# A change to a kernel

A Trainium2 kernel in raw Bass. Each change is traced through the code before it is run; then its result is given, and at the end why.

## The inputs

From the reference program:

~~~python
D_MODEL = 1024
BATCH = 1
SEQ = 512
DEPTH = 1
GDN_HEADS = 4
GDN_HEAD_DIM = 128
GDN_WIDTH = GDN_HEADS * GDN_HEAD_DIM
CONV_WIDTH = 4
GDN_CHUNK = 64
DSA_HEADS = 4
DSA_HEAD_DIM = 128
DSA_WIDTH = DSA_HEADS * DSA_HEAD_DIM
Q_RANK = 256
KV_RANK = 256
IDX_HEADS = 16
IDX_DIM = 64
IDX_TOPK_MAX = 256
Q_BLOCK = 128
REL_BUCKETS = 32
REL_MAX_DIST = 1024
PEER_HEADS = 8
PEER_KEYS = 128
PEER_EXPERTS = PEER_KEYS * PEER_KEYS
PEER_KEY_DIM = 256
PEER_TOPK = 16
PEER_BLOCK = 128
MIX_WIDTH = GDN_WIDTH + DSA_WIDTH
IN_SPLIT_SIZES = (GDN_WIDTH, GDN_WIDTH, GDN_WIDTH, GDN_WIDTH, GDN_HEADS, GDN_HEADS,
                  Q_RANK, KV_RANK, IDX_DIM, IDX_HEADS)
IN_WIDTH = sum(IN_SPLIT_SIZES)
EPS = 1e-6
F32 = jnp.float32
kernel_name = "hybrid_gdn_dsa_peer_block"
_drawn_inputs = setup_inputs
def setup_inputs(seed: int = 0) -> dict:
    key = jax.random.key(seed)
    ks = jax.random.split(key, 24)
    nrm = lambda k, shape, s: jax.random.normal(k, shape, F32) * s
    gain = lambda k, shape: 1.0 + 0.02 * jax.random.normal(k, shape, F32)
    dt = jnp.exp(jax.random.uniform(ks[4], (DEPTH, GDN_HEADS), F32, math.log(1e-3), math.log(1e-1)))
    return {
        "x": nrm(ks[0], (BATCH, SEQ, D_MODEL), 1.0),
        "ln1_g": gain(ks[1], (DEPTH, D_MODEL)),
        "w_in": nrm(ks[2], (DEPTH, D_MODEL, IN_WIDTH), D_MODEL ** -0.5),
        "conv_w": nrm(ks[3], (DEPTH, CONV_WIDTH, 3 * GDN_WIDTH), CONV_WIDTH ** -0.5),
        "a_log": jnp.log(jax.random.uniform(ks[5], (DEPTH, GDN_HEADS), F32, 1.0, 16.0)),
        "dt_bias": dt + jnp.log(-jnp.expm1(-dt)),
        "gdn_norm_g": gain(ks[6], (DEPTH, GDN_HEAD_DIM)),
        "q_norm_g": gain(ks[7], (DEPTH, Q_RANK)),
        "kv_norm_g": gain(ks[8], (DEPTH, KV_RANK)),
        "w_q_up": nrm(ks[9], (DEPTH, Q_RANK, DSA_WIDTH), Q_RANK ** -0.5),
        "w_qidx_up": nrm(ks[10], (DEPTH, Q_RANK, IDX_HEADS * IDX_DIM), Q_RANK ** -0.5),
        "w_kv_up": nrm(ks[11], (DEPTH, KV_RANK, 2 * DSA_WIDTH), KV_RANK ** -0.5),
        "idx_ln_g": gain(ks[12], (DEPTH, IDX_DIM)),
        "idx_ln_b": nrm(ks[13], (DEPTH, IDX_DIM), 0.02),
        "w_out": nrm(ks[14], (DEPTH, MIX_WIDTH, D_MODEL), MIX_WIDTH ** -0.5),
        "ln2_g": gain(ks[15], (DEPTH, D_MODEL)),
        "peer_w_query": nrm(ks[16], (DEPTH, D_MODEL, PEER_HEADS * PEER_KEY_DIM), D_MODEL ** -0.5),
        "peer_sub_keys_1": nrm(ks[17], (DEPTH, PEER_HEADS, PEER_KEYS, PEER_KEY_DIM // 2), (PEER_KEY_DIM // 2) ** -0.5),
        "peer_sub_keys_2": nrm(ks[18], (DEPTH, PEER_HEADS, PEER_KEYS, PEER_KEY_DIM // 2), (PEER_KEY_DIM // 2) ** -0.5),
        "peer_u": nrm(ks[19], (DEPTH, PEER_EXPERTS, D_MODEL), D_MODEL ** -0.5),
        "peer_v": nrm(ks[20], (DEPTH, PEER_EXPERTS, D_MODEL), PEER_HEADS ** -0.5),
        "rel_bias": nrm(ks[21], (REL_BUCKETS, DSA_HEADS), 0.5),
        "final_g": gain(ks[22], (D_MODEL,)),
    }
def setup_inputs(seed=0):
    import zlib
    import numpy as np
    out = dict(_drawn_inputs(seed))
    spreads = {}
    factors = {'gdn_norm_g': 21.178,
     'q_norm_g': 3.041,
     'kv_norm_g': 5.239,
     'idx_ln_g': 3.426,
     'idx_ln_b': 3.719,
     'final_g': 7.969,
     'ln2_g': 7.972}
    for name, (base, spread) in spreads.items():
        noise = np.random.default_rng([zlib.crc32(name.encode()), seed]).standard_normal(out[name].shape)
        drawn = base * np.exp(spread * noise) if base else spread * noise
        out[name] = __import__('jax').numpy.asarray(drawn.astype(out[name].dtype))
    for name, factor in factors.items():
        out[name] = (out[name] * factor).astype(out[name].dtype)
    return out
~~~

## The kernel

This version passes the check below. Parts that the changes do not touch are left out, as marked.

~~~python
from contextlib import ExitStack
import math
import numpy as np
import concourse.bass as bass
from concourse import mybir
F32 = mybir.dt.float32
F32R = mybir.dt.float32r
U32 = mybir.dt.uint32
BF16 = mybir.dt.bfloat16
ACT = mybir.ActivationFunctionType
ALU = mybir.AluOpType
AX = mybir.AxisListType
P = 128
T = 512
NB = T // P
D = 1024
DC = D // P
# ... lines 18 to 23 left out
TOPK = 128
BUCKETS = 32
PH, PK, PTOP = 8, 128, 16
CH = 32
# ... lines 28 to 33 stand in the diff
Z0, CQ0, CKV0, KI0, AB0 = 12, 16, 18, 20, 21
NPROJ = 22
NEG = -1e30
TAKEN = -3.0e38
# ... lines 38 to 41 left out
V_LN1, V_LN2, V_FIN, V_CONV, V_GDN, V_QN, V_KVN, V_IG, V_IB, V_EPS, V_ALOG, V_DTB, V_QK, V_ROWS, V_N = (
# ... lines 43 to 80 left out
class Tables:
# ... lines 82 to 84 left out
        self.bank = [outer.enter_context(nc.psum_tensor(f"bank{i}", [P, T], F32)) for i in range(6)]
        self.pair = outer.enter_context(nc.psum_tensor("bank67", [P, 2 * T], F32))
# ... lines 87 to 89 left out
    def sem(self, name):
        self.held.append(self.nc.alloc_semaphore(name=name))
        return self.held[-1]
# ... lines 93 to 109 left out
def project_stage(t, tag, w_d, n, source, gain, hi, lo, dest, add=None, side=None, y=None, fetch=None, then=None):
    nc = t.nc
    loaded = [t.sem(f"{tag}_loaded{s}") for s in range(2)]
    w_high, w_low, summed, stored, high, low, low_odd = (
        t.sem(f"{tag}_{k}") for k in ("w_high", "w_low", "summed", "stored", "high", "low", "low_odd"))
    side = side(stored) if side else {}
    if fetch:
        arrived, tables_in = [t.sem(f"{tag}_arrived{c}") for c in range(DC // 2)], t.sem(f"{tag}_tables_in")
        norm_cols = slice(0, (C_ONES + 1) * P)
    plain = ((0, 1, n // 2), lambda u, s, k: None)
    if gain is not None:
        squared, added, rooted, inverted, normed = (
            t.sem(f"{tag}_{k}") for k in ("squared", "added", "rooted", "inverted", "normed"))
    with ExitStack() as ctx:
        raw = ctx.enter_context(nc.sbuf_tensor(f"{tag}_raw", [P, 2, D], F32))
# ... lines 125 to 132 left out
        with nc.Block() as block:
            @block.sync
            def _(sp):
                def load(u, k):
                    for s in range(2):
                        if k:
                            sp.wait_ge(w_low, 2 * u + s - 1)
                        sp.dma_start(raw[:, s, :], w_d[2 * u + s]).then_inc(loaded[s], 16)
# ... lines 141 to 154 left out
            def _(act):
                a = nc.scalar.activation
                cuts, other = side.get("scalar", plain)
                def w_split(u, s, first):
# ... lines 159 to 161 left out
                    a(whi[:, s, :], raw[:, s, :], ACT.Copy).then_inc(w_high, 1)
                def store(u, s):
                    if add is None:
                        act.wait_ge(summed, 2 * u + s + 1)
                        a(dest(2 * u + s), t.bank[s][:], ACT.Copy).then_inc(stored, 1)
                def pair(u, k):
# ... lines 168 to 172 left out
                    if k == 0:
# ... lines 174 to 181 left out
                        for c in range(DC):
                            if gain is not None:
                                act.wait_ge(normed, c + 1)
                            a(hi[:, c, :], y[:, c, :], ACT.Copy).then_inc(high, 1)
# ... lines 186 to 258 left out
def convolution(t, proj, conv, sq, root):
    nc = t.nc
    taps, silu, squared, sumsq, rooted, inverted, normed = (
        t.sem("conv_" + k) for k in ("taps", "silu", "squared", "sumsq", "rooted", "inverted", "normed"))
# ... lines 263 to 317 left out
def mixer_stage(t, proj, conv, mix, wqi, a_in):
    nc = t.nc
    s = {n: t.sem("gdn_" + n) for n in (
# ... lines 321 to 325 left out
    s.update({n: t.sem("dsa_" + n) for n in (
# ... lines 327 to 340 left out
    with ExitStack() as ctx:
        def sb(name, shape):
            return ctx.enter_context(nc.sbuf_tensor("gdn_" + name, shape, F32))
# ... lines 344 to 389 left out
        with nc.Block() as block:
            @block.sync
            def _(sp):
# ... lines 393 to 402 left out
                sp.wait_ge(s["dots"], 3 * IH)
                for h in range(H):
                    sp.dma_start(slid[:, h, :], bass.AP(a_in["strip"].tensor, h * W, [[1, P], [1, T]])).then_inc(s["slid"], 16)
# ... lines 406 to 418 left out
            def _(dve):
# ... lines 420 to 557 left out
                for n in range(NCH):
# ... lines 559 to 566 left out
                    for part in range(2):
                        if part:
                            dve.wait_ge(s["ds"], n + 1)
# ... lines 570 to 609 left out
            def _(act):
                a = nc.scalar.activation
                def take_up(n):
# ... lines 613 to 618 left out
                    a(dest, bank[:], ACT.Copy).then_inc(s["up_out"], 1)
                def rectify(q):
                    S = (of_block(q)[0] + 1) * P
                    act.wait_ge(s["dots"], q + 1)
# ... lines 623 to 649 left out
                def turn(h):
                    act.wait_ge(s["a_t"], h + 1)
                    a(at[:, h, :], t.bank[5][:], ACT.Copy).then_inc(s["at"], 1)
# ... lines 653 to 667 left out
                for level in range(1, LEVELS):
                    for h in range(H):
                        act.wait_ge(s["x"], H * (level - 1) + h + 1)
                        a(x_w[:, h, :], t.bank[h % 2][:], ACT.Copy).then_inc(s["xs"], 1)
# ... lines 672 to 674 left out
                for h in range(H):
                    act.wait_ge(s["uw_t"], h + 1)
                    a(x_w[:, h, :], t.bank[4 + h % 2][:], ACT.Copy).then_inc(s["w"], 1)
                for q in range(IH, IH + 4):
                    rectify(q)
                for n in range(NCH):
# ... lines 681 to 683 left out
                    else:
                        h = n - 4
                        act.wait_ge(s["flip"], h + 1)
                        a(bias[:, h, :], t.bank[7][:], ACT.Copy).then_inc(s["bias"], 1)
                    act.wait_ge(s["out"], n + 1)
                    a(qk[:, 0:H, n * CHUNK:(n + 1) * CHUNK],
                      t.bank[5][:, 0:H * CHUNK].rearrange("p (h c) -> p h c", h=H), ACT.Copy).then_inc(s["o_copy"], 1)
# ... lines 691 to 706 left out
                def exps(u):
# ... lines 708 to 711 left out
                    a(pr[:, u % 4, 0:S], lg[:, u % 4, 0:S], ACT.Exp, bias=peak[:, u % 4:u % 4 + 1],
                      accum_out=total[:, u % 4:u % 4 + 1]).then_inc(s["exp"], 1)
                def store(u):
                    b, h = units[u]
                    act.wait_ge(s["pv"], u + 1)
                    a(mix[:, H + h, b * P:(b + 1) * P], t.bank[6 + u % 2][:, 0:P], ACT.Copy).then_inc(s["mixed"], 1)
                exps(0)
                exps(1)
                for u, (b, h) in enumerate(units):
# ... lines 721 to 724 left out
                    a(prt[:, u % 4, 0:S], t.bank[4 + u % 2][:, 0:S], ACT.Copy).then_inc(s["turned"], 1)
# ... lines 726 to 731 left out
            def _(pe):
# ... lines 733 to 801 left out
                def index_dots(q):
# ... lines 803 to 817 left out
                    mm(bank[:, 0:S], up_idx[i // 2][rows, b * P:(b + 1) * P], keys_i[rows, 0:S],
                       start=True, stop=True).then_inc(s["dots"], 1)
# ... lines 820 to 886 left out
                for n in range(NCH):
# ... lines 888 to 900 left out
                    last.then_inc(s["ds"], 1)
# ... lines 902 to 954 left out
                for u, (b, h) in enumerate(units):
# ... lines 956 to 962 left out
                    last.then_inc(s["prob_t"], 1)
                    if u:
                        if u == 1:
# ... lines 966 to 989 stand in the diff
        act_s = sb("act", [P, 4, TD])
        u_hi, u_lo = sb("u_hi", [P, 2, D], F32R), sb("u_lo", [P, 2, D], F32R)
        size = 2 * PH * P
        keys, qb = (early[:, k * size:(k + 1) * size].rearrange("p (a b) -> p a b", b=P) for k in range(2))
        SLOTS = PH * PTOP
        halves = early[:, 2 * size:4 * size].bitcast(BF16)
        mask = halves[:, 0:SLOTS * PTOP].rearrange("p (n a) -> p n a", a=PTOP)
        prod = halves[:, SLOTS * PTOP:3 * SLOTS * PTOP].rearrange("p (s n a) -> p s n a", s=2, a=PTOP)
        val = sb("val", [P, 2, PH, PTOP])
        num = sb("num", [P, 2, PH, PTOP], U32)
        pos, top = sb("pos", [P, PH, PTOP], U32), sb("top", [P, PH, PTOP])
        soft = sb("soft", [P, PH, PTOP])
        work = sb("work", [P, 2, PK])
        cand, cwork = sb("cand", [P, PH, CANDS]), sb("cwork", [P, CANDS])
        num_f = sb("num_f", [P, 2, PH, PTOP])
        step1, second = sb("step1", [P, PH, 2, PTOP // 2], BF16), sb("second", [P, PH, PTOP], BF16)
        pos_two, col_two = sb("pos_two", [P, SLOTS, 2], BF16), sb("col_two", [P, SLOTS, 2], BF16)
# ... lines 1007 to 1015 stand in the diff
        piece = sb("piece", [P, 3, TD, 2], BF16)
        iota = sb("iota", [P, P], BF16)
# ... lines 1018 to 1024 stand in the diff
                for j in range(BODY):
                    step(0, i, j, i == 0)
            for j in range(BODY):
                step(1, 0, j, True)
            with eng.Fori(1, BODIES[1]) as i:
                for j in range(BODY):
                    step(1, i, j, False)
            for j in range(BODY):
                step(2, 0, j, True)
        def number(phase, i, j):
            return START[phase] + BODY * i + j
        def turn(phase, i, j):
            return START[phase] // 4 + BODY // 4 * i + j // 4
        def tokens(i):
            return slice(OWN * P, (OWN + 1) * P) if i == 0 else slice((i - 1) * P, i * P)
        def low_wait(eng, phase, i, j):
            if phase == 0:
                eng.wait_ge(u_low, number(phase, i, j) + 1)
            else:
                eng.wait_ge(u_low_late, number(phase, i, j) + 1 - START[1])
        with nc.Block() as block:
            @block.sync
            def _(sp):
                def load(e, par):
                    sp.dma_start(raw[:, par, :], u_d[e]).then_inc(ld_u[par], 16)
                def store(e, par):
                    sp.wait_ge(active, e + 1)
                    sp.dma_start(active_d[e], act_s[:, par, :]).then_inc(kept_a[par], 16)
                def four(i, late, base):
                    for par in range(4):
                        e = 4 * i + par
                        sp.wait_ge(u_low_late if late else u_low, e - 3 - base)
# ... lines 1057 to 1063 left out
                with sp.Fori(2, START[1] // 4 + 1) as i:
                    four(i, False, 0)
                with sp.Fori(START[1] // 4 + 1, N // 4) as i:
# ... lines 1067 to 1069 left out
                sp.dma_start(ahead["gate"][:, 0], gates_d[:, :, 0:8, :]).then_inc(ahead["g"][0], 16)
                for e in range(4):
                    sp.wait_ge(kept_a[e], 16)
                    sp.dma_start(ahead["act"][:, e, :], active_d[e]).then_inc(ahead["w"][e], 16)
                for e in range(4):
                    sp.wait_ge(u_low_late, N - START[1] - 3 + e)
                    sp.dma_start(raw[:, e, :], v_d[:, e, :]).then_inc(ahead["v"][e], 16)
# ... lines 1077 to 1079 left out
                for par in range(4):
                    sp.wait_ge(kept_a[par], 16 * (N // 4))
            @block.scalar
            def _(act):
                a = nc.scalar.activation
                def gelu(e, par, uses):
# ... lines 1086 to 1088 left out
                    a(act_s[:, par, :], t.bank[par % 2][:, 0:TD], ACT.Gelu).then_inc(active, 1)
                def send(i, j):
                    chunk, half = (j - 3) // 4, (j - 3) % 4
                    if half == 0:
                        act.wait_ge(s["moved"], 2 * (BODY * i + j + 1))
# ... lines 1094 to 1097 left out
                def move(i, j, head):
# ... lines 1099 to 1101 left out
                    for g in range(2):
                        act.wait_ge(s["placed"], 2 * at + g + 1)
                        col = j % 4 * TOK + 4 * g
                        a(table[:, chunk % 2, :, col:col + 4],
                          t.bank[2 + 2 * (j % 2) + g][:].rearrange("p (n e) -> p e n", n=4),
                          ACT.Copy).then_inc(s["moved"], 1)
# ... lines 1108 to 1110 left out
                def keep_slots(i, bank):
                    act.wait_ge(s["slots_t"], i)
                    cols = tokens(i)
                    for k in range(2):
                        a(slot[:, cols, k, :], bank[:, k * P:(k + 1) * P].unsqueeze(2).to_broadcast([P, P, 2]), ACT.Copy)
                    chosen = bank[:, 2 * P:3 * P]
                    a(piece[:, 0, cols, :], chosen.unsqueeze(2).to_broadcast([P, P, 2]), ACT.Copy)
                    a(gate[:, cols], chosen, ACT.Copy).then_inc(s["slots"], 1)
                def step(phase, i, j, head):
                    e = number(phase, i, j)
                    if phase == 0 and j == 0 and i:
                        act.wait_ge(s["scores"], PH * i)
                        a(qb, qy[:, :, tokens(i)], ACT.Copy).then_inc(s["picked"], 1)
                    act.wait_ge(ld_u[j % 4], 16 * (turn(phase, i, j) + 1))
# ... lines 1125 to 1127 left out
                    a(u_hi[:, j % 2, :], raw[:, j % 4, :], ACT.Copy).then_inc(u_high, 1)
                    if not fresh:
                        old = not (head and phase == 0 and j < 6)
                        gelu(e - 2, (j - 2) % 4, turn(phase, i, j - 2) if old else None)
# ... lines 1132 to 1139 left out
                    if phase == 1:
                        if j >= 2:
                            move(i, j - 2, head)
                        elif not head:
                            move(i - 1, BODY + j - 2, False)
                        if j >= 2 and not (head and j < 5):
                            send(i, j - 2)
                        elif j < 2 and not head:
                            send(i - 1, BODY + j - 2)
                    if phase == 2:
                        if j < 2:
                            move(BODIES[1] - 1, BODY + j - 2, False)
                        if 1 <= j < 3:
                            send(BODIES[1] - 1, BODY + j - 2)
# ... lines 1154 to 1173 stand in the diff
                pool.wait_ge(s["turned"], 1)
                gather(0)
# ... lines 1176 to 1182 stand in the diff
            @block.vector
            def _(dve):
                d = nc.vector
                links = [0]
# ... lines 1187 to 1190 left out
                def low(e, j):
                    dve.wait_ge(u_high, e + 1)
                    d.tensor_tensor(u_lo[:, j % 2, :], raw[:, j % 4, :], u_hi[:, j % 2, :].bitcast(F32),
                                    ALU.subtract).then_inc(u_low_late, 1)
# ... lines 1195 to 1203 stand in the diff
                    for h in range(PH):
                        u = PH * i + h
                        dve.wait_ge(s["scores"], u + 1)
                        sc = [t.bank[2 + h % 4][:, side * PK:(side + 1) * PK] for side in range(2)]
# ... lines 1208 to 1219 left out
                        if i:
                            early_dot(DOTS[0] * (i - 1) + h)
                            if h == 1:
                                finish(i - 1)
                def best_pairs(i):
                    for at, (a0, a1, wide) in zip(STARTS_OF, CAND_ROWS):
                        n = a1 - a0
                        last = d.tensor_tensor(
                            cand[:, :, at:at + n * wide].rearrange("p h (a b) -> p h a b", a=n),
                            val[:, 0, :, a0:a1].unsqueeze(3).to_broadcast([P, PH, n, wide]),
                            val[:, 1, :, 0:wide].unsqueeze(2).to_broadcast([P, PH, n, wide]), ALU.add)
                    link(last)
                    for h in range(PH):
                        link(d.max(top[:, h, 0:8], cand[:, h, :]))
                        d.max_index(pos[:, h, 0:8], top[:, h, 0:8], cand[:, h, :])
# ... lines 1235 to 1242 stand in the diff
                    link(d.tensor_tensor(ap[..., 0:width], ap[..., 0:width], ap[..., width:2 * width], ALU.add))
                def list_experts(i):
                    flat = lambda ap: ap.rearrange("p (k two) -> p k two", two=2).unsqueeze(1).to_broadcast(
                        [P, SLOTS, PTOP // 2, 2])
                    pairs_of = lambda ap: ap.unsqueeze(2).to_broadcast([P, SLOTS, PTOP // 2, 2])
                    per_head = lambda ap: ap.unsqueeze(2).to_broadcast([P, PH, PTOP, PTOP])
                    by_head = lambda ap: ap.rearrange("p (h k) a -> p h k a", h=PH)
                    d.tensor_copy(pos_two[:], pos[:].rearrange("p h k -> p (h k)").unsqueeze(2).to_broadcast([P, SLOTS, 2]))
# ... lines 1251 to 1255 left out
                    d.tensor_copy(step1[:, :, 0, 0:1], one[:, :, 0, 0:1])
                    link(d.tensor_tensor(mask.rearrange("p n (k two) -> p n k two", two=2), pairs_of(pos_two[:]),
                                         flat(rows[:, 0, :]), ALU.is_ge))
                    d.tensor_tensor(by_head(prod[:, 0]), by_head(mask),
# ... lines 1260 to 1268 stand in the diff
                    link(d.tensor_tensor(col_two[:], pos_two[:], out[:, 1, :].unsqueeze(2).to_broadcast([P, SLOTS, 2]),
# ... lines 1270 to 1279 stand in the diff
                def finish(i):
                    dve.wait_ge(s["exps"], i + 1)
                    link(d.tensor_reduce(total[:], soft[:], AX.X, ALU.add))
                    link(d.reciprocal(total[:], total[:]))
                    gates_out = out[:, 3, :] if i else gate_own[:]
                    d.tensor_tensor(gates_out.rearrange("p (h k) -> p h k", h=PH), soft[:],
                                    total[:].unsqueeze(2).to_broadcast([P, PH, PTOP]), ALU.mult).then_inc(s["chosen"], 1)
# ... lines 1287 to 1293 left out
                def hots(i, j, head):
                    at = BODY * i + j
                    if not (head and j < 2):
                        dve.wait_ge(s["placed"], 2 * (at - 1))
                    pairs_of = lambda ap, n: ap.unsqueeze(2).to_broadcast([P, n, P // 2, 2])
                    row = iota[:].rearrange("p (k two) -> p k two", two=2).unsqueeze(1).to_broadcast(
                        [P, 2 * TOK, P // 2, 2])
                    d.tensor_tensor(hot[:, j % 2].rearrange("p n s (k two) -> p (n s) k two", two=2), row,
                                    pairs_of(slot[:, bass.ds(at * TOK, TOK)].rearrange("p n s two -> p (n s) two"),
                                             2 * TOK), ALU.is_equal).then_inc(s["hots"], 1)
                    dve.wait_ge(s["hots"], at + 1)
                    for k in range(3):
                        last = d.tensor_tensor(
                            gated[:, j % 2, k].rearrange("p n (k two) -> p n k two", two=2),
                            hot[:, j % 2, :, 1, :].rearrange("p n (k two) -> p n k two", two=2),
                            pairs_of(piece[:, k, bass.ds(at * TOK, TOK), :], TOK), ALU.mult)
                    last.then_inc(s["hot"], 1)
                d.tensor_copy(iota[:], t.c(C_IOTA))
                link(d.tensor_copy(rows[:].rearrange("p a b -> p (a b)"), t.vec[:, V_ROWS:V_ROWS + 2 * PTOP]))
# ... lines 1313 to 1320 left out
                def step(phase, i, j, head):
# ... lines 1322 to 1328 left out
                    if phase == 1:
                        hots(i, j, head)
                    per = DOTS[phase]
                    for q in range(per * j // BODY, per * (j + 1) // BODY):
                        column = FIRST_DOT[phase] + per * i + q
                        landed = 16 * (FIRST_DOT[phase] // RING + per // RING * i + q // RING + 1)
                        take_dot(column, q % RING, landed)
                for j in range(BODY):
                    step(1, 0, j, True)
                with dve.Fori(1, BODIES[1]) as i:
                    for j in range(BODY):
                        step(1, i, j, False)
# ... lines 1341 to 1347 stand in the diff
                pe.wait_ge(keys_in, 16)
                def turn_slots(i, bank):
                    pe.wait_ge(s["chosen"], i + 1)
                    for k, row in enumerate((0, 2, 3)):
                        last = nc.tensor.transpose(bank[:, k * P:(k + 1) * P], out[:, row, :], t.c(C_ID))
                    last.then_inc(s["slots_t"], 1)
                def step(phase, i, j, head):
                    e = number(phase, i, j)
                    if phase == 0 and j < PH:
# ... lines 1357 to 1359 left out
                        if not (head and h < 4):
                            pe.wait_ge(s["taken"], PH * i + h - 3)
                        if i == 3 and h == 1:
                            pe.wait_ge(s["slots"], 1)
                        for side in range(2):
                            k = 2 * h + side
                            last = mm(t.bank[2 + h % 4][:, side * PK:(side + 1) * PK],
                                      qb[:, k, :] if i else qy[:, k, tokens(0)],
                                      keys[:, k, :], start=True, stop=True)
                        last.then_inc(s["scores"], 1)
                    if phase == 0 and head and j == 2:
                        for c in range(DC):
                            last = nc.tensor.transpose(h_tok[:, c * P:(c + 1) * P],
# ... lines 1373 to 1375 left out
                    if not (head and phase == 0 and j < 2):
                        pe.wait_ge(active, e - 1)
                    bank = t.bank[j % 2][:, 0:TD]
                    for c in range(DC):
                        cols = slice(c * P, (c + 1) * P)
                        mm(bank, u_hi[:, j % 2, cols], hi[:, c, 0:TD], start=c == 0, stop=False)
                        mm(bank, u_hi[:, j % 2, cols], lo[:, c, 0:TD], start=False, stop=False)
                        last = mm(bank, u_lo[:, j % 2, cols], hi[:, c, 0:TD], start=False, stop=c == DC - 1)
                    last.then_inc(first, 1)
                    if phase == 0 and i >= 2 and j == 9:
                        pe.wait_ge(s["taken"], PH * i + 6)
                        turn_slots(i - 1, t.bank[3])
                    if phase == 1 and head and j == 3:
                        pe.wait_ge(s["moved"], 3)
                        turn_slots(NB - 1, t.bank[4])
                        pe.wait_ge(s["slots"], NB - 1)
                    if phase == 1:
                        at = BODY * i + j
                        if head and j == 0:
                            pe.wait_ge(s["slots"], NB - 2)
                        pe.wait_ge(s["hot"], at + 1)
                        for g in range(2):
                            if not (head and j < 2):
                                pe.wait_ge(s["moved"], 2 * at + g - 3)
                            for n in range(4):
                                tok = 4 * g + n
                                for k in range(3):
                                    last = mm(t.bank[2 + 2 * (j % 2) + g][:, n * P:(n + 1) * P],
                                              hot[:, j % 2, tok, 0, :], gated[:, j % 2, k, tok, :],
                                              start=k == 0, stop=k == 2)
                            last.then_inc(s["placed"], 1)
                run(pe, step)
def value_stage(t, raw, v_d, gates_d, active_d, w_own, ahead):
    nc = t.nc
    N = PK
# ... lines 1411 to 1416 stand in the diff
        def sb(name, shape, dt=F32):
            return ctx.enter_context(nc.sbuf_tensor("va_" + name, shape, dt))
        v_hi, v_lo = sb("v_hi", [P, 2, D], F32R), sb("v_lo", [P, 2, D], F32R)
# ... lines 1420 to 1431 stand in the diff
                def eight(i, z, head):
                    u = 2 * i + z
                    if not (isinstance(i, int) and i == 0):
                        sp.wait_ge(gated, 8 * u - 8)
                    if not head:
                        sp.dma_start(gate[:, z], gates_d[:, :, bass.ds(8 * u, 8), :]).then_inc(ld_g[z], 16)
                    for k in range(4 if head else 0, 8):
                        e, j = 8 * u + k, k % 4
                        sp.wait_ge(v_low, e - 3)
                        sp.dma_start(raw[:, j, :], v_d[:, e, :]).then_inc(ld_v[j], 16)
                        sp.wait_ge(gated, e - 3)
                        sp.dma_start(act_s[:, j, :], active_d[e]).then_inc(ld_w[j], 16)
                run(sp, eight)
            @block.scalar
            def _(act):
                def eight(i, z, head):
                    u = 2 * i + z
                    for k in range(8):
                        e, j, par = 8 * u + k, k % 4, k % 2
                        act.wait_ge(ld_v[j], 16 * (2 * u + k // 4 + 1))
                        if not (head and k < 2):
                            act.wait_ge(second, e - 1)
# ... lines 1454 to 1465 stand in the diff
                    nc.vector.tensor_tensor(out, a, high.bitcast(F32), ALU.subtract).then_inc(done, 1)
                def eight(i, z, head):
                    u = 2 * i + z
                    dve.wait_ge(ld_g[z], 16 * (i + 1))
                    for k in range(8):
# ... lines 1471 to 1475 left out
                        chunks = [ap.rearrange("p (c n) -> p c n", n=CH) for ap in (w[:, par, :], act_s[:, j, :])]
                        nc.vector.tensor_tensor(chunks[0], chunks[1], gate[:, z, :, k, :], ALU.mult).then_inc(gated, 1)
                        dve.wait_ge(v_high, e + 1)
# ... lines 1479 to 1484 stand in the diff
                        nc.vector.scalar_tensor_tensor(own[:], ring[:, j, :], w_own[:, bass.ds(e, 1)], own[:],
# ... lines 1486 to 1492 stand in the diff
                def tile(e, j, start=False, stop=False):
                    pe.wait_ge(v_low, e + 1)
                    pe.wait_ge(w_low, e + 1)
                    for d in range(DC):
                        bank, cols = t.bank[d][:, 0:TD], slice(d * P, (d + 1) * P)
# ... lines 1498 to 1503 left out
                with pe.Fori(1, N // 2 - 1) as i:
                    tile(2 * i, 0)
                    tile(2 * i + 1, 1)
                tile(N - 2, 0)
                tile(N - 1, 1, stop=True)
                pe.wait_ge(added, N)
                for d in range(DC):
                    nc.tensor.transpose(t.bank[d][:, OWN * P:(OWN + 1) * P], own[:, d * P:(d + 1) * P], t.c(C_ID))
def final_stage(t, x, gain, out_d):
    nc = t.nc
    added, squared, summed, logged, inverted, normed, stored = (
        t.sem(f"final_{n}") for n in ("added", "squared", "summed", "logged", "inverted", "normed", "stored"))
    with ExitStack() as ctx:
        sq = ctx.enter_context(nc.sbuf_tensor("final_sq", [P, DC, T], F32))
        y = ctx.enter_context(nc.sbuf_tensor("final_y", [P, DC, T], F32))
        log = ctx.enter_context(nc.sbuf_tensor("final_log", [P, T], F32))
        inv = ctx.enter_context(nc.sbuf_tensor("final_inv", [P, T], F32))
        with nc.Block() as block:
# ... lines 1522 to 1528 left out
            def _(act):
# ... lines 1530 to 1534 left out
                a(log[:], t.bank[0][:], ACT.Ln, scale=1.0 / D, bias=t.vec[:, V_EPS:V_EPS + 1]).then_inc(logged, 1)
# ... lines 1536 to 1545 left out
            def _(dve):
                for c in range(DC):
                    nc.vector.tensor_tensor(x[:, c, :], x[:, c, :], t.bank[c][:], ALU.add).then_inc(added, 1)
                dve.wait_ge(added, DC)
                dve.wait_ge(inverted, 1)
# ... lines 1551 to 1561 stand in the diff
                out=ring[:, k % RING, :], out_offset=None, in_=v_rows,
                in_offset=bass.IndirectOffsetOnAxis(ap=eidx[:, k:k + 1], axis=0)).then_inc(rows_in[k % RING], 16)
# ... lines 1564 to 1569 stand in the diff
    with ExitStack() as outer:
        t = Tables(nc, outer)
        x = outer.enter_context(nc.sbuf_tensor("x_stream", [P, DC, T], F32))
        with ExitStack() as mixers:
            mix = mixers.enter_context(nc.sbuf_tensor("mix", [P, 2 * H, T], F32))
            with ExitStack() as inner:
                proj = inner.enter_context(nc.sbuf_tensor("proj", [P, NPROJ, PAD + T + 1], F32))
                wqi = inner.enter_context(nc.sbuf_tensor("w_qidx", [P, 2, IH * IDIM], F32))
                with ExitStack() as gdn:
                    conv = gdn.enter_context(nc.sbuf_tensor("conv", [P, QKV_T, T], F32))
                    zeroed = t.sem("pad_zeroed")
                    with nc.Block() as block:
                        @block.vector
                        def _(dve):
                            nc.vector.memset(proj[:, :, 0:PAD], 0.0).then_inc(zeroed, 1)
                    with ExitStack() as split:
                        hi = split.enter_context(nc.sbuf_tensor("h1_hi", [P, DC, T], F32R))
                        lo = split.enter_context(nc.sbuf_tensor("h1_lo", [P, DC, T], F32R))
                        h1 = split.enter_context(nc.sbuf_tensor("h1", [P, DC, T], F32))
                        conv_root = split.enter_context(nc.sbuf_tensor("conv_root", [P, 2, T], F32))
                        project_stage(t, "in", a["w_in"], NPROJ, x, V_LN1, hi, lo, lambda i: proj[:, i, PAD:PAD + T],
                                      side=convolution(t, proj, conv, h1, conv_root), y=h1, fetch=(a["x"], a["constants"], a["vectors"]))
                    mixer_stage(t, proj, conv, mix, wqi, a)
            with ExitStack() as split:
                hi = split.enter_context(nc.sbuf_tensor("mix_hi", [P, DC, T], F32R))
                lo = split.enter_context(nc.sbuf_tensor("mix_lo", [P, DC, T], F32R))
                project_stage(t, "out", a["w_out"], DC, mix, None, hi, lo, lambda i: x[:, i, :],
                              add=lambda i: x[:, i, :])
        t.free_semaphores()
        with ExitStack() as peer:
            eidx = peer.enter_context(nc.sbuf_tensor("own_experts", [P, PH * PTOP], U32))
            w_own = peer.enter_context(nc.sbuf_tensor("own_weights", [P, PH * PTOP], F32))
            hi = peer.enter_context(nc.sbuf_tensor("h2_hi", [P, DC, T], F32R))
            lo = peer.enter_context(nc.sbuf_tensor("h2_lo", [P, DC, T], F32R))
# ... lines 1604 to 1619 stand in the diff
    return np.ascontiguousarray(w.reshape(DC, P, n, P).transpose(2, 1, 0, 3)).reshape(n, P, D)
def layout(inputs):
    f = {k: np.asarray(v) for k, v in inputs.items()}
    w_in = f["w_in"][0]
# ... lines 1624 to 1626 left out
    cols = [w_in[:, 0:ab], w_in[:, rest:idx], w_in[:, idx:idx + IDIM], w_in[:, idx:idx + IDIM],
            w_in[:, ab:rest], w_in[:, idx + IDIM:], np.zeros((D, P - 2 * H - IH), np.float32)]
    vec = np.zeros((P, V_N), np.float32)
    vec[:, V_LN1:V_LN1 + DC] = f["ln1_g"][0].reshape(DC, P).T
    vec[:, V_LN2:V_LN2 + DC] = f["ln2_g"][0].reshape(DC, P).T
# ... lines 1632 to 1643 left out
    vec[:, V_ROWS:V_ROWS + 2 * PTOP] = row_tables()
    keys = np.stack([f["peer_sub_keys_1"][0], f["peer_sub_keys_2"][0]], axis=1)
    return {
        "x": np.ascontiguousarray(f["x"][0].T.reshape(DC, P, T).transpose(1, 0, 2)),
        "constants": constants(), "vectors": vec, "buckets": bucket_rows(),
        "w_in": tiles(np.concatenate(cols, axis=1), NPROJ),
# ... lines 1650 to 1654 left out
        "w_query": tiles(f["peer_w_query"][0], 2 * PH),
        "keys": np.ascontiguousarray(keys.reshape(2 * PH, PK, P).transpose(2, 0, 1)),
        "u": np.ascontiguousarray(f["peer_u"][0].reshape(PK, PK, DC, P).transpose(1, 3, 2, 0)).reshape(PK, P, D),
        "u_rows": f["peer_u"][0],
        "v": f["peer_v"][0].reshape(PK, PK, D),
    }
def kernel(**inputs):
# ... lines 1662 to 1668 left out
    a["active"] = nc.dram_tensor("active_scratch", (PK, P, TD), F32).ap()
    a["gates"] = nc.dram_tensor("gates_scratch", (P, TD // CH, PK, CH), F32).ap()
# ... lines 1671 to 1674 left out
~~~

## The check

Each version is built for the chip and then run in the instruction-level simulator with its race detector on. The run must end, and the outputs must be finite and agree with the reference within bounds. A version can fail by a data race, a semaphore race, a deadlock, NaN or inf, wrong values, a read of memory that it has not written, or a refusal by the build. The simulator fills memory that was never written with NaN and refuses most reads of bytes that still belong to an earlier tile.

## Change 1, to the kernel above

~~~diff
--- before.py
+++ after.py
@@ -28,6 +28,7 @@
 EPS = 1e-6
 PAD = CONV - 1
 OWN = NB - 1
+EARLY_DOTS = 104
 DENSE = NB - 1
 TD = DENSE * P
 QKV_T = 3 * H
@@ -966,24 +967,24 @@
                             pe.wait_ge(s["olog"], H)
                         values(u - 1)
                 values(len(units) - 1)
-def route_stage(t, qy, y, hi, lo, raw, early, u_d, u_rows, gates_d, active_d, v_d, eidx, w_own, ahead):
+def route_stage(t, qy, y, hi, lo, raw, early, u_d, gates_d, active_d, v_d, eidx, w_own, ahead):
     nc = t.nc
     N = PK
     BODY, BODIES = 16, (4, DENSE, 1)
     START = (0, 64, 112)
     TOK = 8
     RING = 4
-    DOTS = (16, 16, 32)
+    DOTS = (16, 16, 8)
     FIRST_DOT = (0, 48, 96)
-    ld_u, keys_in = ahead["u"], ahead["keys"]
+    ld_u, keys_in, rows_in, dot = (ahead[k] for k in ("u", "keys", "u_rows", "dot"))
+    ring, dots, waste, gelu_own, gate_own = (ahead[k] for k in ("u_ring", "dots", "waste", "gelu_own", "gate_own"))
     kept_a = [t.sem(f"rt_active_stored{i}") for i in range(4)]
     sent = [t.sem(f"rt_chunk_sent{i}") for i in range(2)]
-    rows_in = [t.sem(f"rt_rows_in{i}") for i in range(RING)]
     u_high, u_low, u_low_late, first, active = (
         t.sem("rt_" + k) for k in ("u_high", "u_low", "u_low_late", "first", "active"))
     s = {n: t.sem("rt_" + n) for n in (
         "chain", "picked", "scores", "taken", "tops", "exps", "listed", "chosen", "turned", "slots_t", "slots",
-        "iota", "hots", "hot", "placed", "moved", "dot", "gelu")}
+        "iota", "hots", "hot", "placed", "moved", "gelu", "kept")}
     with ExitStack() as ctx:
         def sb(name, shape, dt=F32):
             return ctx.enter_context(nc.sbuf_tensor("rt_" + name, shape, dt))
@@ -1007,9 +1008,6 @@
         rows = sb("rows", [P, 2, PTOP], BF16)
         total = sb("total", [P, PH])
         out = sb("out", [P, 4, SLOTS])
-        gate_own = sb("gate_own", [P, SLOTS])
-        dots, gelu_own = sb("dots", [P, SLOTS]), sb("gelu_own", [P, SLOTS])
-        waste = sb("waste", [P, D], BF16)
         h_tok = t.pair
         slot = sb("slot", [P, TD, 2, 2], BF16)
         gate, rest = sb("gate", [P, TD]), sb("rest", [P, P])
@@ -1018,7 +1016,6 @@
         spare = qy[:].rearrange("p a b -> p (a b)").bitcast(BF16)
         hot = spare[:, 0:4 * TOK * P].rearrange("p (z n k e) -> p z n k e", z=2, n=TOK, k=2)
         gated = spare[:, 4 * TOK * P:10 * TOK * P].rearrange("p (z k n e) -> p z k n e", z=2, k=3, n=TOK)
-        ring = y[:].rearrange("p (r c) t -> p r (c t)", r=RING)
         table = early[:].rearrange("p (z e n) -> p z e n", z=2, e=PK)
         def run(eng, step):
             for i in range(BODIES[0]):
@@ -1154,20 +1151,18 @@
                 run(act, step)
                 gelu(N - 2, 2, N // 4 - 1)
                 gelu(N - 1, 3, N // 4 - 1)
-                act.wait_ge(s["dot"], SLOTS)
-                a(gelu_own[:], dots[:], ACT.Gelu).then_inc(s["gelu"], 1)
+                act.wait_ge(s["placed"], 2 * BODY * BODIES[1])
+                a(ahead["h_tok"], h_tok[:], ACT.Copy).then_inc(s["kept"], 1)
+                act.wait_ge(dot, EARLY_DOTS)
+                a(gelu_own[:, 0:EARLY_DOTS], dots[:, 0:EARLY_DOTS], ACT.Gelu).then_inc(s["gelu"], 1)
+                act.wait_ge(s["kept"], 1)
             @block.gpsimd
             def _(pool):
                 def low(e):
                     pool.wait_ge(u_high, e + 1)
                     nc.gpsimd.tensor_tensor(u_lo[:, e % 2, :], raw[:, e % 4, :], u_hi[:, e % 2, :].bitcast(F32),
                                             ALU.subtract).then_inc(u_low, 1)
-                def gather(k):
-                    if k >= RING:
-                        pool.wait_ge(s["dot"], k - RING + 1)
-                    nc.gpsimd.indirect_dma_start(
-                        out=ring[:, k % RING, :], out_offset=None, in_=u_rows,
-                        in_offset=bass.IndirectOffsetOnAxis(ap=eidx[:, k:k + 1], axis=0)).then_inc(rows_in[k % RING], 16)
+                gather = ahead["gather_u"]
                 for e in range(BODY + 1):
                     low(e)
                 pool.wait_ge(s["listed"], 1)
@@ -1176,7 +1171,7 @@
                 for e in range(BODY + 1, START[1]):
                     low(e)
                     gather(e - BODY)
-                for k in range(START[1] - BODY, SLOTS):
+                for k in range(START[1] - BODY, EARLY_DOTS + RING):
                     gather(k)
                 pool.wait_ge(s["placed"], 2 * BODY * BODIES[1])
                 ahead["gather"](range(RING))
@@ -1195,9 +1190,9 @@
                 def take_dot(k, r, landed):
                     dve.wait_ge(rows_in[r], landed)
                     if not (isinstance(k, int) and k == 0):
-                        dve.wait_ge(s["dot"], k)
+                        dve.wait_ge(dot, k)
                     d.scalar_tensor_tensor(waste[:], ring[:, r, :], 1.0, h_tok[:], ALU.mult, ALU.mult,
-                                           accum_out=dots[:, bass.ds(k, 1)]).then_inc(s["dot"], 1)
+                                           accum_out=dots[:, bass.ds(k, 1)]).then_inc(dot, 1)
                 def early_dot(k):
                     take_dot(k, k % RING, 16 * (k // RING + 1))
                 def best_keys(i):
@@ -1235,8 +1230,8 @@
                         link(d.match_replace(cwork[:], top[:, h, 0:8], cand[:, h, :], TAKEN))
                         link(d.max(top[:, h, 8:16], cwork[:]))
                         link(d.max_index(pos[:, h, 8:16], top[:, h, 8:16], cwork[:]))
-                        if i:
-                            early_dot(DOTS[0] * (i - 1) + PH + h)
+                        if i and h % 2:
+                            early_dot(DOTS[0] * (i - 1) + PH + h // 2)
                     d.tensor_tensor(soft[:], top[:], top[:, :, 0:1].to_broadcast([P, PH, PTOP]),
                                     ALU.subtract).then_inc(s["tops"], 1)
                 def halve(ap, width):
@@ -1260,9 +1255,12 @@
                                     per_head(step1[:].rearrange("p h e m -> p h (e m)")), ALU.mult)
                     link(d.tensor_tensor(prod[:, 1].rearrange("p n (k two) -> p n k two", two=2),
                                          mask.rearrange("p n (k two) -> p n k two", two=2), flat(rows[:, 1, :]), ALU.mult))
+                    own_dot = lambda q: early_dot(DOTS[0] * (i - 1) + PH + PH // 2 + q) if i else None
+                    own_dot(0)
                     both = prod.rearrange("p s n a -> p (s n) a")
                     halve(both, 8)
                     halve(both, 4)
+                    own_dot(1)
                     if i >= 2:
                         dve.wait_ge(s["slots_t"], i - 1)
                     link(d.tensor_reduce(out[:, 0:2, :].rearrange("p s n -> p (s n)"), both[..., 0:4], AX.X, ALU.add))
@@ -1270,10 +1268,12 @@
                                          ALU.subtract))
                     link(d.tensor_tensor(mask.rearrange("p n (k two) -> p n k two", two=2), pairs_of(col_two[:]),
                                          flat(iota[:, 0:PTOP]), ALU.is_equal))
+                    own_dot(2)
                     link(d.tensor_tensor(by_head(prod[:, 0]), by_head(mask), per_head(second[:]), ALU.mult))
                     halve(prod[:, 0], 8)
                     halve(prod[:, 0], 4)
                     link(d.tensor_reduce(out[:, 2, :], prod[:, 0, :, 0:4], AX.X, ALU.add))
+                    own_dot(3)
                     if i == 0:
                         d.scalar_tensor_tensor(eidx[:], out[:, 0, :], float(PK), out[:, 2, :],
                                                ALU.mult, ALU.add).then_inc(s["listed"], 1)
@@ -1341,7 +1341,7 @@
                 for j in range(BODY):
                     step(2, 0, j, True)
                 dve.wait_ge(s["gelu"], 1)
-                d.tensor_tensor(w_own[:], gelu_own[:], gate_own[:], ALU.mult)
+                d.tensor_tensor(w_own[:, 0:EARLY_DOTS], gelu_own[:, 0:EARLY_DOTS], gate_own[:, 0:EARLY_DOTS], ALU.mult)
             @block.tensor
             def _(pe):
                 mm = nc.tensor.matmul
@@ -1411,6 +1411,11 @@
     RING = 4
     ld_v, ld_w, ld_g, rows_in = (ahead[k] for k in ("v", "w", "g", "rows"))
     gate, act_s, ring = (ahead[k] for k in ("gate", "act", "ring"))
+    u_ring, u_rows_in, dot, h_tok = (ahead[k] for k in ("u_ring", "u_rows", "dot", "h_tok"))
+    dots, waste, gelu_own, gate_own = (ahead[k] for k in ("dots", "waste", "gelu_own", "gate_own"))
+    late_gelu = t.sem("va_late_gelu")
+    SLOTS = PH * PTOP
+    LATE = 4 * (SLOTS - EARLY_DOTS)
     v_high, v_low, gated, w_high, w_low, second, added, zeroed = (
         t.sem("va_" + k) for k in ("v_high", "v_low", "gated", "w_high", "w_low", "second", "added", "zeroed"))
     with ExitStack() as ctx:
@@ -1420,12 +1425,16 @@
         w = sb("w", [P, 2, TD])
         w_hi, w_lo = sb("w_hi", [P, 2, TD], F32R), sb("w_lo", [P, 2, TD], F32R)
         own = sb("own", [P, D])
-        def run(eng, body):
+        def run(eng, body, between=None):
             body(0, 0, True)
             body(0, 1, False)
-            with eng.Fori(1, N // 16) as i:
+            with eng.Fori(1, LATE // 16) as i:
                 body(i, 0, False)
                 body(i, 1, False)
+            for u in range(LATE // 8, N // 8):
+                if between:
+                    between(u)
+                body(u // 2, u % 2, False)
         with nc.Block() as block:
             @block.sync
             def _(sp):
@@ -1454,12 +1463,20 @@
                         nc.scalar.activation(v_hi[:, par, :], raw[:, j, :], ACT.Copy).then_inc(v_high, 1)
                         act.wait_ge(gated, e + 1)
                         nc.scalar.activation(w_hi[:, par, :], w[:, par, :], ACT.Copy).then_inc(w_high, 1)
-                run(act, eight)
+                def gelus(u):
+                    if u == LATE // 8:
+                        act.wait_ge(dot, SLOTS)
+                        late = slice(EARLY_DOTS, SLOTS)
+                        nc.scalar.activation(gelu_own[:, late], dots[:, late], ACT.Gelu).then_inc(late_gelu, 1)
+                run(act, eight, gelus)
             @block.gpsimd
             def _(pool):
                 for k in range(RING, N):
                     pool.wait_ge(added, k - RING + 1)
                     ahead["gather"]([k])
+                    m = EARLY_DOTS + RING + (k - RING) // 4
+                    if k % 4 == 0 and m < SLOTS:
+                        ahead["gather_u"](m)
             @block.vector
             def _(dve):
                 def minus(out, a, high, done):
@@ -1479,6 +1496,13 @@
                         minus(v_lo[:, par, :], raw[:, j, :], v_hi[:, par, :], v_low)
                         dve.wait_ge(w_high, e + 1)
                         minus(w_lo[:, par, :], w[:, par, :], w_hi[:, par, :], w_low)
+                        if k % 4 == 0 and not (isinstance(i, int) and 8 * u >= LATE):
+                            r = 2 * z + k // 4
+                            column = EARLY_DOTS + 2 * u + k // 4
+                            dve.wait_ge(u_rows_in[r], 16 * (EARLY_DOTS // RING + i + 1))
+                            dve.wait_ge(dot, column)
+                            nc.vector.scalar_tensor_tensor(waste[:], u_ring[:, r, :], 1.0, h_tok, ALU.mult, ALU.mult,
+                                                           accum_out=dots[:, bass.ds(column, 1)]).then_inc(dot, 1)
                         dve.wait_ge(rows_in[j], 16 * turn)
                         if not (head and k == 0):
                             dve.wait_ge(added, e)
@@ -1486,7 +1510,13 @@
                                                        ALU.mult, ALU.add).then_inc(added, 1)
                 nc.vector.memset(own[:], 0.0).then_inc(zeroed, 1)
                 dve.wait_ge(zeroed, 1)
-                run(dve, eight)
+                def weights(u):
+                    if u == LATE // 8 + 1:
+                        dve.wait_ge(late_gelu, 1)
+                        late = slice(EARLY_DOTS, SLOTS)
+                        nc.vector.tensor_tensor(w_own[:, late], gelu_own[:, late], gate_own[:, late], ALU.mult).then_inc(zeroed, 1)
+                        dve.wait_ge(zeroed, 2)
+                run(dve, eight, weights)
             @block.tensor
             def _(pe):
                 mm = nc.tensor.matmul
@@ -1551,11 +1581,20 @@
                 for c in range(DC):
                     nc.vector.scalar_tensor_tensor(y[:, c, :], x[:, c, :], t.vec[:, gain + c:gain + c + 1],
                                                    inv[:], ALU.mult, ALU.mult).then_inc(normed, 1)
-def peer_buffers(t, qy, early, v_rows, eidx):
+def peer_buffers(t, sb, qy, early, y, u_rows, v_rows, eidx):
     RING = 4
     gates = 2 * TD // CH * 8 * CH
     ring = qy[:, 0:2 * RING, :].rearrange("p (r c) t -> p r (c t)", r=RING)
     rows_in = [t.sem(f"va_rows_in{i}") for i in range(RING)]
+    u_ring = y[:].rearrange("p (r c) t -> p r (c t)", r=RING)
+    u_rows_in = [t.sem(f"rt_rows_in{i}") for i in range(RING)]
+    dot = t.sem("rt_dot")
+    def gather_u(k):
+        if k >= RING:
+            t.nc.gpsimd.wait_ge(dot, k - RING + 1)
+        t.nc.gpsimd.indirect_dma_start(
+            out=u_ring[:, k % RING, :], out_offset=None, in_=u_rows,
+            in_offset=bass.IndirectOffsetOnAxis(ap=eidx[:, k:k + 1], axis=0)).then_inc(u_rows_in[k % RING], 16)
     def gather(ks):
         for k in ks:
             t.nc.gpsimd.indirect_dma_start(
@@ -1564,6 +1603,10 @@
     return {"u": [t.sem(f"rt_u_loaded{i}") for i in range(4)], "keys": t.sem("rt_keys"),
             "v": [t.sem(f"va_v_loaded{i}") for i in range(4)], "w": [t.sem(f"va_w_loaded{i}") for i in range(4)],
             "g": [t.sem(f"va_gates_loaded{i}") for i in range(2)], "rows": rows_in, "ring": ring, "gather": gather,
+            "u_ring": u_ring, "u_rows": u_rows_in, "dot": dot, "gather_u": gather_u,
+            "h_tok": qy[:, 12:14, :].rearrange("p c t -> p (c t)"), "waste": sb("own_waste", [P, D], BF16),
+            "dots": sb("own_dots", [P, PH * PTOP], F32), "gelu_own": sb("own_gelu", [P, PH * PTOP], F32),
+            "gate_own": sb("own_gates", [P, PH * PTOP], F32),
             "gate": early[:, 0:gates].rearrange("p (z c k n) -> p z c k n", z=2, c=TD // CH, k=8),
             "act": early[:, gates:gates + 4 * TD].rearrange("p (j n) -> p j n", j=4)}
 def build(nc, a):
@@ -1604,16 +1647,15 @@
             qy = peer.enter_context(nc.sbuf_tensor("qy", [P, 2 * PH, T], F32))
             raw = peer.enter_context(nc.sbuf_tensor("raw", [P, 4, D], F32))
             early = peer.enter_context(nc.sbuf_tensor("early", [P, 2 * PK * CH], F32))
-            ahead = peer_buffers(t, qy, early, a["v"].rearrange("a b d -> (a b) d"), eidx)
+            y = peer.enter_context(nc.sbuf_tensor("h2", [P, DC, T], F32))
+            ahead = peer_buffers(t, lambda name, shape, dt: peer.enter_context(nc.sbuf_tensor(name, shape, dt)), qy, early, y,
+                                 a["u_rows"], a["v"].rearrange("a b d -> (a b) d"), eidx)
             def first_tiles(sp):
                 sp.dma_start(early[:, 0:2 * PH * P], a["keys"].rearrange("p a b -> p (a b)")).then_inc(ahead["keys"], 16)
                 for e in range(4):
                     sp.dma_start(raw[:, e, :], a["u"][e]).then_inc(ahead["u"][e], 16)
-            with ExitStack() as route:
-                y = route.enter_context(nc.sbuf_tensor("h2", [P, DC, T], F32))
-                project_stage(t, "query", a["w_query"], 2 * PH, x, V_LN2, hi, lo, lambda i: qy[:, i, :], y=y, then=first_tiles)
-                route_stage(t, qy, y, hi, lo, raw, early, a["u"], a["u_rows"], a["gates"], a["active"], a["v"], eidx, w_own,
-                            ahead)
+            project_stage(t, "query", a["w_query"], 2 * PH, x, V_LN2, hi, lo, lambda i: qy[:, i, :], y=y, then=first_tiles)
+            route_stage(t, qy, y, hi, lo, raw, early, a["u"], a["gates"], a["active"], a["v"], eidx, w_own, ahead)
             value_stage(t, raw, a["v"], a["gates"], a["active"], w_own, ahead)
         final_stage(t, x, V_FIN, a["out"])
 def tiles(w, n):
~~~

### Trace

**Step 1. Hunks in order.**
- Constant `EARLY_DOTS = 104`.
- `route_stage`: phase 2 falls from 32 dots to 8. The ring, `dot`, `u_rows` semaphores, `dots`, `waste`, `gelu_own` and `gate_own` now come from `ahead`. New semaphore `kept`.
- ACT tail: copies `h_tok` (`t.pair`, banks 6 and 7) to SBUF, then Gelu on columns 0:104.
- Pool: `gather = ahead["gather_u"]`, with route gathers ending at 107.
- DVE: `dot` renamed; four dots move from `best_pairs` into `list_experts`; `w_own` gets 0:104.
- `value_stage`: `run` is partly unrolled, 24 late dots are added, with a late Gelu and late weights.
- `peer_buffers`, `build`: new buffers, and `h2` moved to the peer scope.

**Step 2. Are phase 0 dots still numbered in order?** `take_dot` waits `dot >= k`, so columns must be issued consecutively.
- For i=1, `best_keys` issues 0..7. `best_pairs` at h=1,3,5,7 issues 8+h//2 = 8,9,10,11. `own_dot(0..3)` issues 12..15.
- For i=3 they are 32..47, and phase 1 starts at `FIRST_DOT[1]` = 48.
- For i=0 `own_dot` yields None. The `if i` tests rest on the Python loop `for i in range(NB)`.

The sequence has no gap.

**Step 3. Can the moved dots deadlock with Pool?** Pool runs `low(e)` then `gather(e - BODY)`, and gather k waits `dot >= k-3`.
- At i=2, `own_dot(1)` is dot 29, whose gather follows `low(45)`. It needs `u_high` 46.
- `own_dot(1)` comes before DVE's `slots_t` wait, so could ACT or PE be waiting for DVE by then? PE's `turn_slots` at e=41 needs `taken` 22 and `chosen` 2. Both come from `best_keys(2)`, where `finish(1)` runs at h=1.
- `low(41)` is preceded by gather 24, which needs dot 21, also in `best_keys(2)`.
- `tops` now needs only dots through 27 instead of 31, so an `exps` wait is met earlier than before.
- Dot 47 needs gather 47, after `low(63)`. That is still phase 0, and `finish(3)` is wanted only in phase 1.

ACT's exact `exps` and `keep_slots` places stand in lines left out. On the printed lines there is no cycle.

**Step 4. Phases 1 and 2.** Phase 1 covers 48..95. Phase 2 has `per`=8: q=0 gives column 96, slot 0, landed 16·25. The last, q=7 at j=15, gives column 103, slot 3, landed 16·26. Gather 103 is that slot's 26th, so the count matches. Pool's last route gather, 107, waits `dot >= 104`, which is reachable. Each gather waits until the dot that read its slot is done, so no two DMAs are in flight on one slot's semaphore.

**Step 5. Is the copied `h_tok` safe?** Destination: `qy[:, 12:14, :]`. `hot` and `gated` span 10·8·128 = 10240 BF16, which is 5120 fp32, rows 0..9. The value ring takes rows 0..7. Rows 12 and 13 were read by PE for scores and by ACT for `qb`. `act.wait_ge(s["placed"], 96)` comes after PE's phase 0, and ACT is past its own copies. The write meets no reader.

Source: PE wrote `h_tok` at phase 0, j=2. The same PE wait orders this read after it. `act.wait_ge(s["kept"], 1)` ends ACT's block after the copy completes, before value-stage matmuls reuse banks 6 and 7.

**Step 6. Does ACT's read of banks 6 and 7 meet DVE's dots?** The copy precedes `act.wait_ge(dot, EARLY_DOTS)`, and DVE reads `h_tok[:]` through dot 103. No semaphore puts dot 103 before the copy. Both are reads, so no value is in question in ordinary memory terms. The Trainium skill's PSUM page, however, counts reads against reads on one bank and quadrant as a collision.

How near are they? ACT first finishes `gelu(127)`, which waits for PE's last 24 matmuls of 384 columns, which wait for the last `u_low_late`. If DVE's `low(127)` precedes dot 103 in its step (lines left out), the dot has that whole span to finish: one 1024-element pass, about 1.1 µs, against several µs. Row 103 was requested after dot 100, several steps earlier. An overlap needs a late gather. This stays open as a possible read/read bank conflict, not a certain one.

**Step 7. Value-stage loop.** `LATE` = 4·24 = 96. `run` does u=0,1; `Fori(1, 6)` gives u=2..11; Python does u=12..15. All 16 are covered, and all engines using `run` get the same sequence. With integer i=6, `ld_g` waits 16·7, and `sp` waits `gated >= 8u-8`. These are the same values as the register form.

**Step 8. Late dots.** At u=0, k=0: column 104, r=0, landed 16·27; gather 104 is slot 0's 27th. At u=3 (i=1, z=1), k=4: column 111, r=3, landed 16·28, correct. The last, u=11, k=4: column 127, r=3, 16·32, correct. For u=12, 8u=96 skips the dot.

Gathers: k=4 issues 108 after `added >= 1`, and waits `dot >= 105`. Dot 104 ran at e=0 before its `added`, so that is met. k=80 issues 127; it needs `added` 77 and `dot` 124, and dot 123 is at e=76. Dot 127 is consumed at e=92. Pool always runs ahead of DVE's need, so neither blocks the other for good.

Operands: `u_ring` and `h_tok` are SBUF and start at partition 0, so there is no quadrant split. `waste` has one writer engine, ordered by `dot`.

**Step 9. Late weights.** ACT at u=12 waits `dot >= 128`, produced at e=92; ACT has already issued through e=95, so DVE is not starved. DVE at u=13 waits `late_gelu`, writes `w_own[:, 104:128]`, then waits `zeroed >= 2`. The first late column read is e=104, exactly u=13. The memset increment was waited on earlier, so only the multiply can meet 2. `gate_own` was written by `finish(0)`, and `dots` 104.. by the late dots.

**Step 10. Lifetimes and space.** `h2` now outlives route, as the late gathers need. Project and route already held it. Three 512-byte buffers and `waste` at 2 KiB move out to the peer scope, about 3.5 KiB more in the query projection. The value stage gains 16 KiB for `h2` but lacks route's many buffers. `eidx` was already in the peer scope. The semaphores `dot` and `rt_rows_in` were moved, not duplicated; two are new.

**Step 11. Weighing.** Numbering, gather counts, weight timing and reuse of `qy` all close. The one remaining fault candidate is Step 6's unordered pair of PSUM reads, which time separates on the likely schedule and which changes no data. The riskiest new access otherwise is the copy into `qy` rows 12 and 13, closed by `act.wait_ge(s["placed"], 2 * BODY * BODIES[1])`. The forecast is a pass, with the bank conflict as the chief doubt.

Verdict before the run: it passes the check (chance of passing: 73 in 100).

### Result

The version failed with a data race.

~~~text
PsumBankConflict: PSUM bank conflict (core 0): Activation READ(bank67) and the earlier DVE READ(bank67) both use PSUM bank 6, partitions 0-31, and nothing orders them: the earlier instruction is DVE instruction #1524 and engine Activation is only synchronized with DVE instructions through #1523.
Prior Instruction I-8024 : DVE TensorScalarPtr wait:S[rt_dot]>=103 out=[dt.bfloat16@own_waste_set:[[1024, 128], [1, 1024]], dt.float32@own_dots_set+103:[[128, 128], [1, 1]]] in=[dt.float32@h2_set+3072:[[4096, 128], [1, 1024]], 1, dt.float32@bank67_set:[[1024, 128], [1, 1024]]] op0=AluOpType.mult reverse0=False op1=AluOpType.mult reverse1=False apply_transpose=False is_tensor_scalar_addr=False is_scalar_tensor_tensor=True is_tensor_tensor_scan=False negate_second_output=False  update:S[rt_dot]++1
Current Instruction I-5286 : ACT Activation wait:S[rt_placed]>=96 out=[dt.float32@qy_set+6144:[[8192, 128], [1, 1024]]] in=[dt.float32@bank67_set:[[1024, 128], [1, 1024]], 0, 1, 0] func=ActivationFunctionType.Copy  update:S[rt_kept]++1
~~~

## Trying a fix

Step 6 found it: ACT I-5286 reads `bank67` after `rt_placed` 96, while DVE I-8024, the dot for column 103, reads it too; ACT is synchronized only through #1523, not #1524. The copy must follow `dot` reaching 104, so the existing `act.wait_ge(dot, EARLY_DOTS)` belongs before it.

~~~diff
--- before.py
+++ after.py
@@ -1153,6 +1153,6 @@
                 gelu(N - 1, 3, N // 4 - 1)
                 act.wait_ge(s["placed"], 2 * BODY * BODIES[1])
+                act.wait_ge(dot, EARLY_DOTS)
                 a(ahead["h_tok"], h_tok[:], ACT.Copy).then_inc(s["kept"], 1)
-                act.wait_ge(dot, EARLY_DOTS)
                 a(gelu_own[:, 0:EARLY_DOTS], dots[:, 0:EARLY_DOTS], ACT.Gelu).then_inc(s["gelu"], 1)
                 act.wait_ge(s["kept"], 1)
~~~

Count 104 is the increment of dot 103, the last DVE read of `bank67` in the route stage, so every dot then precedes the copy. The Gelu still follows the same wait. No deadlock is added: dot 103 needs neither `kept` nor `gelu`, and Pool issues gather 103 without ACT's tail. The value stage's late dots read the SBUF copy. The remaining risk is a second fault there, which the first run may never have reached. Chance of passing: 88 in 100.

The patched version passed the check.

The run confirms that with `act.wait_ge(dot, EARLY_DOTS)` above the copy the check finds no fault, the value stage included; the patched version was not run on a chip. The patch cures the fault: the copy now follows dot 103.

## Why change 1 failed

The deciding rule comes from the Trainium skill's PSUM page, and the check applies it: two engines on one bank and quadrant collide, reads against reads included, so such reads need an order.

Before the change ACT's tail read `dots` in SBUF after `act.wait_ge(s["dot"], SLOTS)` and left `h_tok` in PSUM to DVE.

A chip is exposed: on overlap that page gives `PSUM_COLLISION`, status 1004 and mostly wrong data for colliding readers. Whether these two reads overlap in time on a chip was not tried.

The trace in hindsight. Step 6 found the exact pair, stated "No semaphore puts dot 103 before the copy" and recalled the collision rule, then left it open because an overlap "needs a late gather". That assumed the check turns on likely timing. The check's race detector asks for an order, and Step 6 had already shown there is none.

Step 11's "changes no data" is false too: the same page says colliding reads mostly return wrong data. Step 6's "Row 103 was requested after dot 100" holds only as a count: gather 103 waits `dot >= 100`, which the dot of column 99 reaches.

Step 4's "Pool's last route gather, 107, waits `dot >= 104`" is right, and it orders Pool, not ACT. The counts of Steps 2, 7 and 8 and the weight timing of Step 9 hold on the printed lines, and the patched version, which keeps those lines, raised no second fault.

To carry over. When a change adds an engine's access to a PSUM bank, a read included, find what orders it before or after each access that another engine makes to the same bank and 32-partition quadrant. The order may run either way, and it may come through a chain of waits or a barrier. If nothing orders a pair, the check reports a conflict however far apart the two seem in time.
